# A change to a kernel

A Trainium2 kernel in Tile. Each change is traced through the code before it is run; then its result is given, and at the end why.

## The inputs

From the reference program:

~~~python
D_MODEL = 2048
BATCH = 1
SEQ = 256
DEPTH = 1
FOX_HEAD_DIM = 128
FOX_WIDTH = D_MODEL // 2
FOX_HEADS = FOX_WIDTH // FOX_HEAD_DIM
RWKV_HEAD_DIM = 64
RWKV_WIDTH = D_MODEL // 2
RWKV_HEADS = RWKV_WIDTH // RWKV_HEAD_DIM
DECAY_LORA = max(32, int(round(D_MODEL ** 0.5 * 1.8 / 32)) * 32)
AAA_LORA = max(32, int(round(D_MODEL ** 0.5 * 1.8 / 32)) * 32)
Q_BLOCK = 128
RMS_EPS = 1e-6
GN_EPS = 64e-5
L2_EPS = 1e-12
FOX_SIZES = (FOX_WIDTH, FOX_WIDTH, FOX_WIDTH, FOX_WIDTH, FOX_HEADS)
RWKV_SIZES = (RWKV_WIDTH, RWKV_WIDTH, RWKV_WIDTH, RWKV_WIDTH, DECAY_LORA, AAA_LORA)
FOX_COLS = sum(FOX_SIZES)
RWKV_COLS = sum(RWKV_SIZES)
IN_COLS = FOX_COLS + RWKV_COLS + 2 * D_MODEL
CHUNK = 64
EPS = 1e-6
CONV_WIDTH = 1024
CONV_K = 3
MLA_HEADS = 16
Q_LORA = 512
KV_LORA = 512
QK_NOPE = 128
QK_ROPE = 64
V_HEAD = 128
MLA_WIDTH = MLA_HEADS * V_HEAD
ROPE_THETA = 10000.0
MEM_TOKENS = 256
MEM_HEADS = 4
MEM_HEAD_DIM = 256
MEM_WIDTH = MEM_HEADS * MEM_HEAD_DIM
def setup_inputs(seed=0):
    out = dict(first_inputs(seed))
    for name, value in second_inputs(seed + 1).items():
        if name != "x":
            out[name + "_2"] = value
    return out
def setup_inputs(seed=0):
    import zlib
    import numpy as np
    out = dict(_drawn_inputs(seed))
    spreads = {}
    factors = {'rwkv_w2': 8.0,
     'rwkv_a0': 5.337,
     'rwkv_k_k': 4.762,
     'rwkv_k_a': 3.73,
     'rwkv_r_k': 4.365,
     'rwkv_ln_w': 4.186,
     'rwkv_ln_b': 8.0,
     'norm_g_2': 4.478,
     'mla_q_norm_g_2': 40.998,
     'mla_kv_norm_g_2': 50.559,
     'mla_qn_nope_g_2': 40.382,
     'mla_qn_rope_g_2': 58.968,
     'mla_kn_nope_g_2': 48.071,
     'mla_kn_rope_g_2': 61.665,
     'mem_norm_g_2': 36.639,
     'mem_qn_g_2': 42.091,
     'mem_kn_g_2': 46.526}
    for name, (base, spread) in spreads.items():
        noise = np.random.default_rng([zlib.crc32(name.encode()), seed]).standard_normal(out[name].shape)
        drawn = base * np.exp(spread * noise) if base else spread * noise
        out[name] = __import__('jax').numpy.asarray(drawn.astype(out[name].dtype))
    for name, factor in factors.items():
        out[name] = (out[name] * factor).astype(out[name].dtype)
    return out
~~~

## The kernel

This version passes the check below. Parts that the changes do not touch are left out, as marked.

~~~python
import math
from contextlib import ExitStack
import numpy as np
import concourse.bass as bass
import concourse.tile as tile
from concourse import mybir
from concourse._compat import with_exitstack
F32 = mybir.dt.float32
F32R = mybir.dt.float32r
I32 = mybir.dt.int32
AF = mybir.ActivationFunctionType
ALU = mybir.AluOpType
AX = mybir.AxisListType
PSUM = bass.MemoryType.PSUM
DRAM = bass.MemoryType.DRAM
NEG = -1.0e30
def _tiles(start, n):
    return [[(start + 128 * i, 128)] for i in range(n)]
def weight_groups():
    g = []
    def add(name, src, k, tiles, tm=False):
        g.append({"name": name, "src": src, "kt": k // 128, "tiles": tiles, "tm": tm})
# ... lines 23 to 50 left out
    def conv(b):
        for i, nm in enumerate(("cg", "cu", "cz", "cb")):
            add(f"{nm}{b}", w, 2048, _tiles((0, 2048, 3072, 1024)[i] + 512 * b, 4), tm=True)
    def heads(h):
        if h % 2 == 0:
            add(f"qr{h // 2}", "w_uq_2", 512,
                [[(192 * (8 * (h // 2) + 2 * i + e) + 128, 64) for e in range(2)] for i in range(4)], tm=True)
        add(f"qn{h}", "w_uq_2", 512, [[(192 * (4 * h + i), 128)] for i in range(4)], tm=True)
        add(f"kn{h}", "w_ukv_2", 512, [[(256 * (4 * h + i), 128)] for i in range(4)], tm=True)
        add(f"kv{h}", "w_ukv_2", 512, [[(256 * (4 * h + i) + 128, 128)] for i in range(4)], tm=True)
    def gated(gate, start, proj, src, k, j):
        add(f"{gate}{j}", w, 2048, _tiles(start + 512 * j, 4), tm=True)
        add(f"{proj}{j}", src, k, _tiles(512 * j, 4), tm=True)
# ... lines 64 to 109 left out
PARAMS = [
# ... lines 111 to 115 left out
PCOL = {}
# ... lines 117 to 120 left out
NPAR = _o
def pack_params(inp):
    def flat(n):
        return np.asarray(inp[n]).reshape(-1)
    mix = flat("rwkv_shift_mix")
    zeros = np.zeros(128, np.float32)
    def padded(v):
        return np.concatenate([v, zeros[:128 - len(v)]])
    fb = np.zeros(128, np.float32)
    fb[96:104] = flat("fox_forget_bias")
    v = {
# ... lines 132 to 137 left out
        "qr_g": np.tile(flat("mla_qn_rope_g_2"), 2), "kn_g": flat("mla_kn_nope_g_2"),
        "kr_g": np.tile(flat("mla_kn_rope_g_2"), 2), "mem_g": flat("mem_norm_g_2"),
# ... lines 140 to 145 left out
CONSTS = [("ident", 128), ("invf", 1), ("sgn", 1), ("rmask", 128), ("cmask", 256)]
CCOL = {}
# ... lines 148 to 151 left out
NCON = _o
NCON2 = CCOL["rmask"][0]
def make_consts():
# ... lines 155 to 162 left out
    v = {
        "ident": np.eye(128), "rmask": rmask * 1.0, "cmask": np.concatenate([np.zeros((128, 128)), causal], 1),
        "invf": np.tile(inv, 4)[:, None], "sgn": np.where(s < 32, -1.0, 1.0)[:, None]
# ... lines 166 to 170 left out
SELS = [("e64", 224), ("e128", 224), ("blk", 128), ("cen", 128), ("row", 8)]
SCOL = {}
# ... lines 173 to 176 left out
NSEL = _o
def make_selectors():
    p = np.arange(128)
    x = np.arange(224) - 96
    e64 = x[None, :] // 16 == p[:, None] // 64
    e128 = np.tile(x // 32 == 0, (128, 1))
    blk = (p[:, None] // 64) == (p[None, :] // 64)
    row = (p[:, None] % 32 == np.arange(8)[None, :]) & (p[:, None] < 64)
    return np.concatenate([e64, e128, blk, np.eye(128) - blk / 64.0, row], 1).astype(np.float32)
@with_exitstack
def hybrid_kernel(ctx: ExitStack, tc: tile.TileContext, io, out):
    nc = tc.nc
    TE, ACT, DVE, POOL = nc.tensor, nc.scalar, nc.vector, nc.gpsimd
    clock = {"pe": 0.0, "dve": 0.0, "act": 0.0}
    def fsz(ap):
        n = 1
        for s in ap.shape[1:]:
            n *= s
        return n
    def tt(o, a, b, op):
        clock["dve"] += CD + fsz(o) / 960.0
        DVE.tensor_tensor(out=o, in0=a, in1=b, op=op)
    def mul(o, a, b):
        tt(o, a, b, ALU.mult)
    def add(o, a, b):
        tt(o, a, b, ALU.add)
    def sub(o, a, b):
        tt(o, a, b, ALU.subtract)
    def ts(o, a, s1, op0, s2=None, op1=None):
        clock["dve"] += CD + fsz(o) / 1920.0
        if op1 is None:
            DVE.tensor_scalar(out=o, in0=a, scalar1=s1, scalar2=None, op0=op0)
        else:
            DVE.tensor_scalar(out=o, in0=a, scalar1=s1, scalar2=s2, op0=op0, op1=op1)
    def stt(o, a, s, b, op0, op1):
        clock["dve"] += CD + fsz(o) / 960.0
        DVE.scalar_tensor_tensor(out=o, in0=a, scalar=s, in1=b, op0=op0, op1=op1)
    def vcopy(o, a):
        clock["dve"] += CD + fsz(o) / 1920.0
        DVE.tensor_copy(o, a)
    def red(o, a, op):
        clock["dve"] += CD + fsz(a) / 960.0
        DVE.tensor_reduce(out=o, in_=a, axis=AX.X, op=op)
    def act(o, a, f, scale=1.0, bias=None, accum=None):
        clock["act"] += CA + fsz(o) / 1200.0
        kw = {}
        if bias is not None:
            kw["bias"] = bias
        if accum is not None:
            kw["accum_out"] = accum
        ACT.activation(out=o, in_=a, func=f, scale=scale, **kw)
    def acopy(o, a, scale=1.0):
        act(o, a, AF.Copy, scale=scale)
    def mm(o, l, r, start=True, stop=True):
        n = fsz(o)
        clock["pe"] += max(PEF + n / 2400.0, 0.109) if l.dtype == F32R else max(n / 600.0, fsz(l) / 1200.0)
        TE.matmul(o, lhsT=l, rhs=r, start=start, stop=stop)
    cpool = ctx.enter_context(tc.tile_pool(name="const", bufs=1))
    wpool = ctx.enter_context(tc.tile_pool(name="wts", bufs=4))
    apool = ctx.enter_context(tc.tile_pool(name="acts", bufs=NA4))
    spool = ctx.enter_context(tc.tile_pool(name="small", bufs=NB1))
    gpool = ctx.enter_context(tc.tile_pool(name="gps", bufs=5, space=PSUM))
    ppool = ctx.enter_context(tc.tile_pool(name="sps", bufs=3, space=PSUM))
    dpool = ctx.enter_context(tc.tile_pool(name="scr", bufs=1, space=DRAM))
    serial = [0]
    def nm(s):
        serial[0] += 1
        return f"{s}_{serial[0]}"
    def a4(name, dt=F32):
        return apool.tile([128, 4, 256], dt, name=nm(name), tag="a4")
    def b1(name, dt=F32, shape=(128, 256)):
        return spool.tile(list(shape), dt, name=nm(name), tag="b1")
    def b2(name, dt=F32):
        return spool.tile([128, 512], dt, name=nm(name), tag="b2", bufs=NB2)
    def ev(name, n=256):
        return spool.tile([128, 512], F32, name=nm(name), tag="ev", bufs=2)[:, :n]
    def tiny(name, n):
        return spool.tile([128, n], F32, name=nm(name), tag="tiny", bufs=8)
    def bank(name):
        return ppool.tile([128, 512], F32, name=nm(name), tag="s")
    par = cpool.tile([128, NPAR], F32, name="par")
    con = cpool.tile([128, NCON2], F32, name="con")
    con1 = cpool.tile([128, NCON - NCON2], F32, name="con1", tag="early_late2")
    xt = [a4("xt") for _ in range(4)]
    nc.scalar.dma_start(out=par, in_=io["params"])
    def pc(n, i=0, k=1, p0=0, p1=128):
        o = PCOL[n][0]
        return par[p0:p1, o + i:o + i + k]
    def cc(n, p0=0, p1=128, c0=0, c1=None):
        o, w = CCOL[n]
        t, o = (con, o) if o < NCON2 else (con1, o - NCON2)
        return t[p0:p1, o + c0:o + (w if c1 is None else c1)]
    def sel(n, c0, c1, p1=128):
        return conr[0:p1, SCOL[n] + c0:SCOL[n] + c1]
    conr = cpool.tile([128, NSEL], F32R, name="conr")
    ones_r = conr[:, SCOL["e128"] + 96:SCOL["e128"] + 97].to_broadcast([128, 128])
    one1 = cpool.tile([128, 1], F32, name="one1")
# ... lines 274 to 278 left out
    omm = cpool.tile([128, 34], F32, name="omm")
    hw0 = cpool.tile([128, 8], F32, name="hw0")
    ha0 = cpool.tile([128, 8], F32, name="ha0")
    ka2 = cpool.tile([128, 8], F32, name="ka2")
    oka = cpool.tile([128, 8], F32, name="oka")
    qns = cpool.tile([128, 2], F32, name="qns")
    mqs = cpool.tile([128, 2], F32, name="mqs")
    def derive_params():
        mu0 = PCOL["mu_r"][0]
        ts(omm, par[:, mu0:mu0 + 34], -1.0, ALU.mult, 1.0, ALU.add)
        ts(hw0, pc("w0", 0, 8), 0.5, ALU.mult)
        ts(ha0, pc("a0", 0, 8), 0.5, ALU.mult)
        ts(ka2, pc("k_a", 0, 8), 0.5, ALU.mult)
        ts(oka, pc("k_a", 0, 8), -0.5, ALU.mult, 1.0, ALU.add)
        ts(qns, par[:, PCOL["qn_g"][0]:PCOL["qn_g"][0] + 2], 192.0 ** -0.5, ALU.mult)
        ts(mqs, pc("mqn_g", 0, 2), 256.0 ** -0.5, ALU.mult)
    MU = {"r": ("mu_r", 0), "kr": ("mu_kr", 8), "vr": ("mu_vr", 16), "zb": ("mu_zb", 24), "wd": ("mu_wd", 32), "ad": ("mu_ad", 33)}
# ... lines 296 to 299 left out
    def block_at(i):
        if i >= 12:
            return i
        return 4 + 2 * (i // 3) + i % 3 - 1 if i % 3 else i // 3
    def half(p):
        return slice(512 * p, 512 * p + 512)
    def dma_to(n):
        while st["dma"] < min(n, nblk):
            i = st["dma"]
            j = block_at(i)
            raw_t[j] = wpool.tile([128, 1024], F32, name=nm("raw"), tag="raw", bufs=NRAW)
# ... lines 311 to 323 left out
    def conv_to(n):
        while st["conv"] < min(n, nblk):
# ... lines 326 to 328 left out
            hi_t[j] = wpool.tile([128, 1024], F32R, name=nm("whi"), tag="hi", bufs=NHI)
            lo_t[j] = wpool.tile([128, 1024], F32R, name=nm("wlo"), tag="lo", bufs=NHI)
# ... lines 331 to 334 left out
            st["conv"] += 1
            dma_to(i + 1 + NRAW)
    pace = {'m': MARGIN[0], 's': SLACK[0]}
    jobs = []
    class Job:
        def __init__(self, gen):
            self.gen, self.done, self.soft, self.ready = gen, False, False, 0.0
        def step(self):
            before = dict(clock)
            try:
                self.soft = next(self.gen) == SOFT
            except StopIteration:
                self.done = True
            for e in ("dve", "act"):
                if clock[e] > before[e]:
                    self.ready = max(self.ready, clock[e] + HOP)
        def waits(self):
            return self.done or (not self.soft and clock["pe"] < self.ready)
    forced = [False]
    def lag(n=LAG):
        t = clock["pe"] + n
        while clock["pe"] < t and not forced[0]:
            yield
    def spawn(gen, first=False):
        j = Job(gen)
        jobs.insert(0 if first else len(jobs), j)
        return j
    def finish(*js):
        forced[0] = True
        while any(not j.done for j in js):
            for j in js:
                if not j.done:
                    j.step()
        forced[0] = False
        jobs[:] = [j for j in jobs if not j.done]
    def busy():
        return max(clock["dve"], clock["act"]) > clock["pe"] + pace['m']
    def pump():
        for e in ("dve", "act"):
            clock[e] = max(clock[e], clock["pe"] - pace['s'])
        for j in list(jobs[:MAXJOBS]):
            for _ in range(NSTEP):
                if busy() or j.waits():
                    break
                j.step()
                if not j.soft:
                    break
        jobs[:] = [j for j in jobs if not j.done]
    def gemm(name, pairs, evac):
        e = byname[name]
        cols, per, kt, base, nt = e["cols"], e["per"], e["kt"], e["off"], len(e["tiles"])
# ... lines 386 to 388 left out
        for b0 in range(0, e["nb"], step):
            bl = list(range(base + b0, base + min(b0 + step, e["nb"])))
            conv_to(bl[-1] + 1)
            conv_to(bl[-1] + 1 + AHEAD)
            ks = [(b, i, (b - base) * per + i) for b in bl for i in range(per)]
            if acc is None:
                acc = [gpool.tile([128, 512], F32, name=nm(f"acc.{name}"), tag="g") for _ in range(2 if e["tm"] else nt)]
# ... lines 396 to 429 left out
    def tm4(t):
        return t.rearrange("p a b -> p (a b)").rearrange("p (t c) -> p t c", t=2)
# ... lines 432 to 463 left out
    def to_channels(x, dst, gain):
        for i in range(2):
            ps = bank("tc").rearrange("p (c t) -> p c t", c=2)
            for c in range(2):
                for t in range(2):
                    o = 256 * i + 128 * c
                    TE.transpose(ps[:, c, 128 * t:128 * t + 128], in_=x[:, t, o:o + 128], identity=cc("ident"))
                    clock["pe"] += 0.11
            yield
            for c in range(2):
                acopy(dst[:, 2 * i + c, :], ps[:, c, :], scale=gain(2 * i + c))
            yield
    def evac_rows(d, b, name):
        t4 = tm4(out4(name))
        d[b] = t4
        return lambda t, ps: acopy(t4[:, t, :], ps)
    def make_pair(q, x, pair):
        making[q, id(pair[0])] = spawn(to_pair(x, pair), True)
    def split(src, hi, lo):
        acopy(hi, src)
        sub(lo, src, hi.bitcast(F32))
    def mm2(o, l, hi, lo, start=True, stop=True):
        mm(o, l, hi, start=start, stop=False)
        mm(o, l, lo, start=False, stop=stop)
    def new_pair(name):
        return a4(name + "h", F32R), a4(name + "l", F32R)
    def claim(t):
        DVE.memset(t[:, 0, 0:1].bitcast(F32) if t.dtype != F32 else t[:, 0, 0:1], 0.0)
        return t
    def out4(name, dt=F32):
        return claim(a4(name, dt))
    def out_pair(name):
        return tuple(claim(t) for t in new_pair(name))
# ... lines 497 to 513 left out
    def run(gen):
        for _ in gen:
            pass
    def rs512(x, n=512):
        y, t, g = b2("rsy"), b2("rst"), b2("rsg")
        yield from rsqrt(x, y[:, :n], t[:, :n], g[:, :n])
        rs512.out = y[:, :n]
    def head_rs(sq, which, scale, eps, op=ALU.add):
# ... lines 522 to 533 left out
        d = dpool.tile([8, 256], F32, name=nm("hd"), tag="hd", bufs=4)
# ... lines 535 to 547 left out
    la2f = la2.rearrange("p a b -> p (a b)")
    dma_to(NRAW)
    def fold(sq, r, i):
        add(sq[:, 0:2, :], sq[:, 0:2, :], sq[:, 2:4, :])
        if i:
            add(r, r, sq[:, 0, :])
            add(r, r, sq[:, 1, :])
        else:
            add(r, sq[:, 0, :], sq[:, 1, :])
    def sumsq_start(tiles):
        ps = bank("ssq")
        r = b1("sqr")
        for i, x in enumerate(tiles):
            sq = a4("sq")
            act(sq, x, AF.Square)
            fold(sq, r, i)
            yield
        mm(ps[:, :256], ones, r)
        sumsq_start.out = ps[:, :256]
    def mean_rsqrt(ps, n, eps):
        ms = b1("ms")
        ts(ms, ps, 1.0 / n, ALU.mult, eps, ALU.add)
        y = b1("rsn")
        t, g = b1("t"), b1("g")
        yield from rsqrt(ms, y, t, g)
        mean_rsqrt.out = y
    def norm_pairs(tiles, gain, rs, name, pairs):
        for i, x in enumerate(tiles):
            f = a4("nf")
            for c in range(4):
                stt(f[:, c, :], x[:, c, :], gain(4 * i + c), rs, ALU.mult, ALU.mult)
            p = new_pair(name)
            split(f, p[0], p[1])
            pairs.append(p)
            yield
    xg = []
    r0 = b1("sqr")
    def start_tile(i):
        x = xt[i]
        p = new_pair("xg")
        xg.append(p)
        for cs in ((range(2), range(2, 4)) if i == 0 else (range(4),)):
            for c in cs:
                acopy(p[0][:, c, :], x[:, c, :], scale=pc("norm_gain", 4 * i + c))
            for c in cs:
                stt(p[1][:, c, :], x[:, c, :], pc("norm_gain", 4 * i + c), p[0].bitcast(F32)[:, c, :], ALU.mult,
                    ALU.subtract)
            if cs[0] == 0:
                conv_to(3 * i + 1)
    def start_squares(i):
        sq = a4("sq")
        act(sq, xt[i], AF.Square)
        fold(sq, r0, i)
    def halves():
        d = {}
        def f(c):
            if c // 2 not in d:
                d[c // 2] = ev("late", 512)
            return d[c // 2][:, 256 * (c % 2):256 * (c % 2) + 256]
        return f
    def shifted(dst, ps, key, c, p1=128, late=None):
        name, o = MU[key]
        acopy(dst, ps, scale=omm[0:p1, o + c:o + c + 1])
        if late is None:
            stt(dst[:, 1:256], ps[:, 0:255], pc(name, c, 1, 0, p1), dst[:, 1:256], ALU.mult, ALU.add)
        else:
            acopy(late[:, 0:255], ps[:, 0:255], scale=pc(name, c, 1, 0, p1))
            add(dst[:, 1:256], dst[:, 1:256], late[:, 0:255])
# ... lines 616 to 618 left out
    def evac_shift(key, b):
        t = out4(key)
        rkv[key, b] = t
        late = halves()
        def f(c, ps):
            shifted(t[:, c, :], ps, key, 4 * b + c, late=late(c))
        return f
    def evac_scaled(key, b):
        t, xs = out4(key), out4("xs")
        rkv[key, b] = t
        def f(c, ps):
            acopy(xs[:, c, :], ps)
            mul(xs[:, c, :], xs[:, c, :], rs)
            shifted(t[:, c, :], xs[:, c, :], key, 4 * b + c)
        return f
    acc_l = [bank("lora")[:, :256] for _ in range(2)]
    acc_r = [gpool.tile([128, 512], F32, name=nm("acc.r0"), tag="g")[:, :256] for _ in range(4)]
# ... lines 636 to 669 left out
    def start_job():
        yield from norm_pairs(xt, lambda c: pc("norm_gain", c), rs, "h", h)
        xt.clear()
    j0 = spawn(start_job())
    TH = [a4("TH") for _ in range(2)]
    TA = [a4("TA") for _ in range(2)]
    cneg = cpool.tile([128, 256], F32R, name="cneg", tag="early_late")
    ctm = cpool.tile([128, 16], F32, name="ctm")
# ... lines 678 to 729 left out
    YB = [None, None]
    def rwkv_job(b):
# ... lines 732 to 736 left out
        LW = a4("LW")
# ... lines 738 to 742 left out
        LC = a4("LC")
# ... lines 744 to 755 left out
        KK, SQ = a4("KK"), a4("SQ")
# ... lines 757 to 764 left out
        AR = [a4("AR").rearrange("p a b -> p (a b)").rearrange("p (u k s) -> p u k s", u=8, k=2) for _ in range(2)]
        BK = [a4("BK").rearrange("p a b -> p (a b)").rearrange("p (u k s) -> p u k s", u=8, k=2) for _ in range(2)]
# ... lines 767 to 773 left out
        AV = a4("AV")
# ... lines 775 to 799 left out
        BV = a4("BV")
# ... lines 801 to 810 left out
        BT = [a4("BT").rearrange("p a b -> p (a b)").rearrange("p (u k) -> p u k", u=8) for _ in range(2)]
        SV = [a4("SV").rearrange("p a b -> p (a b)").rearrange("p (u k s) -> p u k s", u=8, k=2) for _ in range(2)]
# ... lines 813 to 834 left out
        GG = []
        Ld = dpool.tile([2, 2, 16, 32, 32], F32, name=nm("Ld"), tag="Ld", bufs=2)
# ... lines 837 to 858 left out
        LB = flat(W1)[0:64, :].rearrange("p (s t) -> p s t", s=32)
        XB = flat(W2)[0:64, :].rearrange("p (t c) -> p t c", t=32)
        XT = flat(W2)[64:128, :].rearrange("p (c t) -> p c t", c=32)
# ... lines 862 to 864 left out
        YF = a4("YF").rearrange("p a b -> p (a b)").rearrange("p (u t) -> p u t", u=16)
        POOL.memset(YF, 0.0)
        yield from lag()
        for j in range(31):
            n, w = 31 - j, j + 1
            o = 512 * (j % 2)
            TM = flat(W3)[0:64, o:o + n * w].rearrange("p (i c) -> p i c", i=n)
# ... lines 872 to 876 left out
        Xd = dpool.tile([2, 2, 16, 32, 32], F32, name=nm("Xd"), tag="Xd", bufs=2)
        Yd = dpool.tile([2, 2, 16, 32, 32], F32, name=nm("Yd"), tag="Yd", bufs=2)
        POOL.dma_start(out=Xd.rearrange("a b u s t -> (a b u) (s t)"), in_=flat(W2)[0:64, :])
        POOL.dma_start(out=Yd.rearrange("a b u s t -> (a b u) (s t)"), in_=flat(W2)[64:128, :])
        XA = b2("XA").rearrange("p (u c) -> p u c", u=16)
# ... lines 882 to 898 left out
        UA = b2("UA").rearrange("p (u c) -> p u c", u=16)
# ... lines 900 to 917 left out
        ZL = a4("ZL").rearrange("p a b -> p (a b)").rearrange("p (u v) -> p u v", u=16)
# ... lines 919 to 928 left out
        S = None
        for c in range(4):
            u_of = lambda j: 4 * j + c
            Z = ZL[:, c:16:4, :]
# ... lines 933 to 972 left out
            if c < 3:
                S = b1("S").rearrange("p (j v) -> p j v", j=4)
# ... lines 975 to 984 left out
        CE, SQ = a4("CE"), a4("SQ")
# ... lines 986 to 1008 left out
    def evac_q(b):
        t = out4("fq")
        fq[b] = t
        return lambda c, ps: acopy(t[:, c, :], ps, scale=128.0 ** -0.5)
    def evac_copy(d, b, name):
        t = out4(name)
        d[b] = t
        return lambda c, ps: acopy(t[:, c, :], ps)
    def evac_tm(d, b, name):
        def f(t, ps):
            if t not in d:
                d[t] = a4(name).rearrange("p a b -> p (a b)")
            acopy(d[t][:, 512 * b:512 * b + 512], ps)
        return f
    def silu2(dst, ps):
        t = ev("th")
        act(t, ps, AF.Tanh, scale=0.5)
        stt(dst, t, 1.0, ps, ALU.add, ALU.mult)
    def evac_silu(d, b, name):
        t = out4(name)
        d[b] = t
        return lambda c, ps: silu2(t[:, c, :], ps)
# ... lines 1031 to 1044 left out
    def fox_job(b):
# ... lines 1046 to 1048 left out
        for i in range(4):
# ... lines 1050 to 1071 left out
            PT = b2("PT")
# ... lines 1073 to 1090 left out
    def rwkv_second():
        finish_inline = jr0
        while not finish_inline.done:
            yield
        yield from rwkv_job(1)
    jr1 = spawn(rwkv_second())
    jf, fzd = [], set()
    def evac_v(b):
        t4 = out4("fv").rearrange("p a b -> p (a b)")
        fv[b] = t4
        return lambda t, ps: acopy(t4[:, 512 * t:512 * t + 512], ps)
# ... lines 1102 to 1109 left out
    def evac_zb(b):
        t = out4("szb")
        szb[b] = t
        late = halves()
        def f(c, ps):
            d = b1("zb")
            shifted(d, ps, "zb", 4 * b + c, late=late(c))
            silu2(t[:, c, :], d)
        return f
    for b in range(2):
        gemm(f"zb{b}", h, evac_zb(b))
    def gate(d):
        g = tm4(out4("gate"))
        d["g"] = g
        return lambda t, ps: act(g[:, t, :], ps, AF.Tanh, scale=0.5)
    gt = {}
    MF = []
# ... lines 1127 to 1158 left out
        def evac_pr(t, ps, mf=MF[j], g=gb[j]):
            x = ev("pr", 512)
            stt(x, g[:, t, :], 1.0, ps, ALU.add, ALU.mult)
            add(mf[:, t, :], mf[:, t, :], x)
# ... lines 1163 to 1169 left out
    def mem_job():
        mt = []
        for i in range(4):
            t = a4("mt")
            POOL.dma_start(out=t, in_=io["memT"][:, 4 * i:4 * i + 4, :])
            mt.append(t)
        yield
        yield
        yield from sumsq_start(mt)
        yield from mean_rsqrt(sumsq_start.out, 2048.0, 1e-6)
        yield from norm_pairs(mt, lambda c: pc("mem_g", c), mean_rsqrt.out, "memn", memn)
# ... lines 1181 to 1186 left out
    def x1_sums(j, x):
        g = tm4(a4("x1g"))
        XG.append(g)
        for t in range(2):
            mul(g[:, t, :], x[:, t, :], fg[j // 2][:, j % 2, :])
            act(b2("sq1"), x[:, t, :], AF.Square, accum=sums[:, 0, t, j:j + 1])
            yield
            act(b2("sq2"), g[:, t, :], AF.Square, accum=sums[:, 1, t, j:j + 1])
        yield
# ... lines 1196 to 1200 left out
        def evac_x1(t, ps, x=x):
            stt(x[:, t, :], ps, 0.5, x[:, t, :], ALU.mult, ALU.add)
# ... lines 1203 to 1206 left out
    xbd = [dpool.tile([128, 2, 512], F32, name=nm("xbd")) for _ in range(4)]
# ... lines 1208 to 1236 left out
    def mem_norm(d, gain):
        for b in range(2):
            yield from tm_norm(d[b], 256, 1e-6)
            t = a4("mc")
            yield from to_channels(d[b], t, lambda c: gain(c % 2))
            d[b] = t
# ... lines 1243 to 1248 left out
    rope = cpool.tile([128, 2, 2, 2, 64], F32, name="rope")
# ... lines 1250 to 1283 left out
    def turn(x, i, n):
        v = x.rearrange("p t (n c) -> p t n c", c=64)
        b = a4("turn").rearrange("p a b -> p (a b)")[:, :128 * n].rearrange("p (t n c) -> p t n c", t=2, c=64)
        tab = lambda j: rope[:, i, j, :, :].unsqueeze(2).to_broadcast([128, 2, n, 64])
        mul(b, v, tab(1))
        mul(v, v, tab(0))
        yield
        sub(v[:, :, :, 0:32], v[:, :, :, 0:32], b[:, :, :, 32:64])
        add(v[:, :, :, 32:64], v[:, :, :, 32:64], b[:, :, :, 0:32])
        yield
# ... lines 1294 to 1296 left out
    def latent_job(d, gain, name):
        x = d[0]
        yield from tm_norm(x, 512, 1e-6)
        p = new_pair(name)
        lat[name] = [p]
        yield from to_pair(x, p, lambda c: pc(gain, c))
    KRh = cpool.tile([128, 256], F32R, name="KRh", tag="early_late")
    KRl2 = cpool.tile([128, 2, 256], F32R, name="KRl", tag="early_late2")
# ... lines 1305 to 1363 left out
        def evac_cz(t, ps):
            act(z[:, t, :], ps, AF.Tanh, scale=0.5)
            stt(z[:, t, :], z[:, t, :], 1.0, ps, ALU.add, ALU.mult)
        gemm(f"cz{b}", h2, evac_cz)
        p = out_pair("oc")
        oc.append(p)
        def evac_cb(t, ps):
            finish(jc)
            mul(g[:, t, :], g[:, t, :], ps)
            stt(g[:, t, :], z[:, t, :], 0.5, g[:, t, :], ALU.mult, ALU.mult)
        gemm(f"cb{b}", h2, evac_cb)
        make_pair(b, g, p)
    lo = {}
    qr, qn, kn, kv = {}, {}, {}, {}
    def mla_job(g):
        qt, kt_, o = a4("qc"), a4("kc"), a4("mo")
        lo[g] = o
        for x, t, gain in ((qn[g], qt, qns[:, 0:1]), (kn[g], kt_, pc("kn_g"))):
            yield from tm_norm(x, 128, 1e-6)
            yield from to_channels(x, t, lambda c: gain)
        for i in range(4):
            hd = 4 * g + i
            q, k = qt[:, i, :], kt_[:, i, :]
            qro = qr[hd // 8][hd % 2][:, (hd % 8) // 2, :]
            ps = bank("ls")
            outs = [ps[:, 0:128], ps[:, 128:384]]
            for t, w in enumerate(outs):
                mm(w, q[:, 128 * t:128 * t + 128], k[:, 0:128 + 128 * t], start=t == 0, stop=False)
            for t, w in enumerate(outs):
                for x in (KRh, KRl[hd % 2]):
                    mm(w, qro[:, 128 * t:128 * t + 128], x[:, 0:128 + 128 * t], start=False, stop=t == 1 and x is not KRh)
            yield
            DVE.memset(ps[0:64, 64:128], NEG)
            DVE.memset(ps[0:64, 320:384], NEG)
            clock["dve"] += 0.5
            sm = b2("sm")
            parts = [sm[:, 0:128], sm[:, 128:384]]
            yield from softmax_rows([ps[:, 0:128], ps[:, 128:384]], parts, None)
            pt = bank("lpt")
            for j in range(3):
                TE.transpose(pt[:, 128 * j:128 * j + 128], in_=sm[:, 128 * j:128 * j + 128], identity=cc("ident"))
                clock["pe"] += 0.11
            yield
            PT = b2("PT")
            acopy(PT[:, 0:384], pt[:, 0:384])
            yield
            po = bank("lpo")
            v0, v1 = kv[g][:, 128 * i:128 * i + 128], kv[g][:, 512 + 128 * i:640 + 128 * i]
            mm(po[:, 0:128], v0, PT[:, 0:128])
            mm(po[:, 128:256], v0, PT[:, 128:256], start=True, stop=False)
            mm(po[:, 128:256], v1, PT[:, 256:384], start=False, stop=True)
            yield
            acopy(o[:, i, :], po[:, 0:256])
        del qn[g], kn[g], kv[g]
    jq = {}
    def q_rope_all(g):
        x = qr.pop(g)
        yield from tm_norm(x, 64, 1e-6)
        yield from turn(x, 0, 8)
        both = [a4("qro", F32R) for _ in range(2)]
        for i in range(2):
            ps = bank("tc").rearrange("p (c t) -> p c t", c=2)
            for c in range(2):
                for t in range(2):
                    o = 256 * i + 128 * c
                    TE.transpose(ps[:, c, 128 * t:128 * t + 128], in_=x[:, t, o:o + 128], identity=cc("ident"))
                    clock["pe"] += 0.11
            yield
            cs = slice(2 * i, 2 * i + 2)
            for e in range(2):
                p, o = slice(64 * e, 64 * e + 64), slice(64 - 64 * e, 128 - 64 * e)
                acopy(both[e][p, cs, :], ps[p, :, :])
                sub(both[e][o, cs, :], ps[p, :, :], both[e][p, cs, :].bitcast(F32))
            yield
        qr[g] = both
    def mla_seq(g, after):
        while any(not j.done for j in after):
            yield
        yield from mla_job(g)
    prev = []
    def head_groups(g):
        if g % 2 == 0:
            gemm(f"qr{g // 2}", lat["cq"], evac_rows(qr, g // 2, "qr"))
            jq[g // 2] = spawn(q_rope_all(g // 2))
        gemm(f"qn{g}", lat["cq"], evac_rows(qn, g, "qn"))
        gemm(f"kn{g}", lat["ckv"], evac_rows(kn, g, "kn"))
        t4 = out4("kv").rearrange("p a b -> p (a b)")
        kv[g] = t4
        gemm(f"kv{g}", lat["ckv"], lambda t, ps: acopy(t4[:, 512 * t:512 * t + 512], ps))
        prev.append(spawn(mla_seq(g, [jq[g // 2]] + prev[-1:])))
    mq, szm, om = {}, {}, []
    def mem_attn():
        yield from mem_norm(mq, lambda c: mqs[:, c:c + 1])
        for b in range(2):
            p = new_pair("om")
            for e in range(2):
                hd = 2 * b + e
                ps = bank("ms")
                for t in range(2):
                    for c in range(2):
                        mm(ps[:, 256 * t:256 * t + 256], mq[b][:, 2 * e + c, 128 * t:128 * t + 128], mk[b][:, 2 * e + c, :],
                           start=c == 0, stop=c == 1)
                    yield
                sm = b2("msm")
                parts = [sm[:, 0:256], sm[:, 256:512]]
                yield from softmax_rows([ps[:, 0:256], ps[:, 256:512]], parts, None)
                pt = bank("mpt")
                for mt in range(2):
                    for t in range(2):
                        o = 256 * mt + 128 * t
                        TE.transpose(pt[:, o:o + 128], in_=sm[:, 256 * t + 128 * mt:256 * t + 128 * mt + 128],
                                     identity=cc("ident"))
                        clock["pe"] += 0.11
                yield
                PT = b2("mPT")
                acopy(PT, pt)
                yield
                po = bank("mpo")
                for c in range(2):
                    for mt in range(2):
                        mm(po[:, 256 * c:256 * c + 256], mv[mt][:, 256 * hd + 128 * c:256 * hd + 128 * c + 128],
                           PT[:, 256 * mt:256 * mt + 256], start=mt == 0, stop=mt == 1)
                    yield
                of = b2("mof").rearrange("p (a b) -> p a b", a=2)
                cs = slice(2 * e, 2 * e + 2)
                stt(of, po.rearrange("p (a b) -> p a b", a=2), 0.5, szm[b][:, cs, :], ALU.mult, ALU.mult)
                split(of, p[0][:, cs, :], p[1][:, cs, :])
                yield
            om.append(p)
    MG = []
    def evac_gated(j):
        if j == len(MG):
            m0 = tm4(out4("mg"))
            MG.append(m0)
            return lambda t, ps: stt(m0[:, t, :], gt["g"][:, t, :], 1.0, ps, ALU.add, ALU.mult)
        mg = MG[j]
        def f(t, ps):
            x = ev("ga", 512)
            stt(x, gt["g"][:, t, :], 1.0, ps, ALU.add, ALU.mult)
            add(mg[:, t, :], mg[:, t, :], x)
        return f
    for b in range(2):
        gemm(f"mq{b}", h2, evac_rows(mq, b, "mq"))
    for b in range(2):
        gemm(f"mz{b}", h2, evac_silu(szm, b, "szm"))
    finish(*jl2)
    finish(*jk)
    ja = spawn(mem_attn())
    head_groups(0)
    conv_groups(0)
    head_groups(1)
    conv_groups(1)
    finish(ja)
    mq.clear(), mk.clear(), mv.clear(), szm.clear()
    for j in range(4):
        gemm(f"gm{j}", h2, gate(gt))
        gemm(f"mo{j}", om, evac_gated(j))
        if j == 0:
            head_groups(2)
    om.clear()
    for j in range(4):
        gemm(f"gc{j}", h2, gate(gt))
        gemm(f"co{j}", oc, evac_gated(j))
        if j == 0:
            head_groups(3)
            lat.clear()
    oc.clear()
    finish(*prev)
    ol = []
    for j in range(4):
        p = out_pair("ol")
        ol.append(p)
        def evac_lz(c, ps, p=p, j=j):
            t = b1("lz")
            silu2(t, ps)
            stt(t, t, 0.5, lo[j][:, c, :], ALU.mult, ALU.mult)
            split(t, p[0][:, c, :], p[1][:, c, :])
        gemm(f"lz{j}", h2, evac_lz)
    lo.clear()
    mg = []
    for j in range(4):
        gemm(f"gl{j}", h2, gate(gt))
        p = out_pair("mg")
        mg.append(p)
        gemm(f"lo{j}", ol, evac_gated(j))
        make_pair(j, MG[j], p)
    MG.clear()
    ol.clear()
    h2.clear()
    def evac_out(j):
        x = tm4(a4("xo"))
        nc.gpsimd.dma_start(out=x, in_=xbd[j])
        def f(t, ps):
            stt(x[:, t, :], ps, 0.5, x[:, t, :], ALU.mult, ALU.add)
            nc.sync.dma_start(out=out[128 * t:128 * t + 128, 512 * j:512 * j + 512], in_=x[:, t, :])
        return f
    for j in range(4):
        gemm(f"w2{j}", mg, evac_out(j))
NWARM = 5
MAGIC = 12582912.0
TWO_PI = (6.28125, 0.0019350051879882812, 3.0199159819567e-07)
NA4, NB1, NB2 = 32, 7, 5
NRAW, NHI, AHEAD = 4, 4, 3
MARGIN, SLACK = (1.5, 0), (1.5, 1)
MAXJOBS, NSTEP = 3, 6
CD, CA, PEF = 0.15, 0.17, 0.0133
LAG, HOP = 5, 1.5
SOFT = 1
def kernel(**inputs):
    import concourse.bacc as bacc
    from concourse.bass_utils import run_bass_kernel_spmd
    a = {k: np.asarray(v) for k, v in inputs.items()}
    def channel_major(v):
        return np.ascontiguousarray(v.reshape(256, 16, 128).transpose(2, 1, 0))
    arrays = {
        "xT": channel_major(a["x"]),
        "xtm": np.ascontiguousarray(a["x"].reshape(2, 128, 4, 512).transpose(1, 2, 0, 3)),
        "fng": np.ascontiguousarray(np.broadcast_to(a["final_norm_gain"].reshape(1, 2048), (128, 2048))),
        "cwt": np.ascontiguousarray(np.broadcast_to(
            a["conv_w_2"].reshape(3, 2, 512).transpose(1, 0, 2)[None], (128, 2, 3, 512))),
        "memT": channel_major(a["mem_2"]),
        "pos": np.ascontiguousarray(a["positions_2"].reshape(2, 128).T),
        "ropeg": np.ascontiguousarray(np.broadcast_to(np.stack(
            [a["mla_qn_rope_g_2"].reshape(64), a["mla_kn_rope_g_2"].reshape(64),
             np.tile(np.power(10000.0, -np.arange(32) / 32).astype(np.float32), 2)])[None], (128, 3, 64))),
        "params": pack_params(a),
        "consts": make_consts(),
        "selectors": make_selectors(),
        "w2": np.ascontiguousarray(a["rwkv_w2"].reshape(96, 1024)),
        "a2": np.ascontiguousarray(a["rwkv_a2"].reshape(96, 1024)),
        "W": pack_weights(a),
    }
    nc = bacc.Bacc("TRN2", target_bir_lowering=False, num_devices=1)
    io = {n: nc.dram_tensor(f"in_{n}", v.shape, mybir.dt.from_np(v.dtype), kind="ExternalInput").ap()
          for n, v in arrays.items()}
    out = nc.dram_tensor("out_tm", (256, 2048), F32, kind="ExternalOutput").ap()
    with tile.TileContext(nc, schedule_with_timeline_sim=True) as tc:
        hybrid_kernel(tc, io, out)
    r = run_bass_kernel_spmd(nc, [{f"in_{n}": v for n, v in arrays.items()}], core_ids=[0])
    return np.asarray(r.results[0]["out_tm"]).reshape(1, 256, 2048)
~~~

## The check

Each version is built for the chip and then run in the instruction-level simulator with its race detector on. The run must end, and the outputs must be finite and agree with the reference within bounds. A version can fail by a data race, a semaphore race, a deadlock, NaN or inf, wrong values, a read of memory that it has not written, or a refusal by the build. The simulator fills memory that was never written with NaN and refuses most reads of bytes that still belong to an earlier tile. Tile gives a tile its slot at its first write; tiles of one tag take their slots in the order in which the code first writes them, while other ready work may be reordered; a deadlock over slots is found when the kernel is built. The race detector takes semaphore waits and drains, with what follows from them, as order. Queue order serves between TensorE's matmuls and transposes, except in the row-tile case below; on another engine it does not order a compute instruction's write after an earlier compute instruction's read, whatever the distance. It also counts as data races, when nothing orders them, two engines on one PSUM bank and 32-partition quadrant, reads included; two matmuls from different row tiles of one tiling mode into one bank and quadrant; and two Pool instructions in which different Q7 cores both read or both write the same 16 partitions, the cores being counted from each operand's start partition. A wait on an engine's compute instruction covers its earlier compute instructions. Most reads of SBUF or PSUM bytes last written under another tensor's name are refused, padding included.

## Change 1, to the kernel above

~~~diff
--- before.py
+++ after.py
@@ -1562,8 +1562,8 @@
 NWARM = 5
 MAGIC = 12582912.0
 TWO_PI = (6.28125, 0.0019350051879882812, 3.0199159819567e-07)
-NA4, NB1, NB2 = 32, 7, 5
-NRAW, NHI, AHEAD = 4, 4, 3
+NA4, NB1, NB2 = 31, 7, 5
+NRAW, NHI, AHEAD = 3, 5, 4
 MARGIN, SLACK = (1.5, 0), (1.5, 1)
 MAXJOBS, NSTEP = 3, 6
 CD, CA, PEF = 0.15, 0.17, 0.0133
~~~

### Trace

1. The diff is one hunk. `NA4` goes 32 to 31: slots of tag "a4". `NRAW` 4 to 3: slots of tag "raw", and the lookahead `dma_to(i + 1 + NRAW)`. `NHI` 4 to 5: slots of tags "hi" and "lo". `AHEAD` 3 to 4: `conv_to(bl[-1] + 1 + AHEAD)`. `NB1`, `NB2`, PSUM pools, shapes and operands stay.

2. Space. An a4 tile is [128, 4, 256] F32, 4096 bytes per partition; raw, hi and lo are [128, 1024] at 4 bytes, also 4096. Before: 32 + 4 + 4 + 4 = 44 slots, 180224 bytes. After: 31 + 3 + 5 + 5 = 44 slots, 180224 bytes. Growth is zero, and the Trainium skill's SBUF page gives about 208 KiB usable, a limit the unchanged total already met. No refusal for space follows.

3. Raw ring. Does the prefetch overrun three slots? At start, `dma_to(NRAW)` loads stream indices 0, 1, 2. Converting i = 0 ends in `dma_to(4)`, which adds index 3. Its slot is that of index 0, read by the conversion issued just before. In the middle, i = 100 asks for indices up to 103, and 103 reuses the slot of 100. At the end `min(n, nblk)` caps the request. Each new raw tile waits only on a conversion already written in the code, so no cycle arises here.

4. `block_at` permutes the first twelve: indices 0, 1, 2, 3, 4, 5 give blocks 0, 4, 5, 1, 6, 7. Both `dma_to` and the dictionaries go by the permuted j. It holds no ring-size constant, so three raw slots and five hi slots keep the order.

5. Hi and lo ring. For a trip with one block b, `conv_to(b + 1)` then `conv_to(b + 5)` leaves b to b + 4 converted: five tiles in five slots. Previously b to b + 3 sat in four. The step is on a line left out. If a trip takes two blocks, b to b + 5 are requested, six tiles in five slots; the sixth conversion waits for the matmuls on b. Those need b, already converted, and an accumulator, not the sixth tile. With other ready work free to move, that wait resolves.

6. Could the extra lookahead read a block early or late? `conv_to` fills `hi_t[j]` in sequence, and the first call guarantees the needed block. Conversion also advances the model clocks through its copies, so `pump` may place job steps elsewhere. Each job keeps its own steps in order and is held by `finish`, the `.done` loops and `fzd` until its inputs are written, so placement likely alters slot order, not values.

7. A4 slots shrink by one. Does a required live set exceed 31? Take the second layer during `head_groups(2)`: `h2` 8, `lat` 4, `om` 4, `oc` 4, `lo` 2, `MG` 1, gate 1, making 24. `qr` 1, `qn`, `kn`, `kv` make 28. `turn` makes 29 and then goes; the two `qro` tiles make 30 with `qr` alive, and 29 after it dies. In `mla_job` `qc` replaces `qn` and `kc` replaces `kn` after a peak of 30, and `mo` settles the set at 30.

8. `MG[1]` to `MG[3]` claims come in the following gemms. If one is reached at 31 or more, it waits for `kv`, `qc`, `kc`. Once `mo` is written, the attention steps that free these use already written a4 tiles and rotating b2 and PSUM tiles, none waiting on `MG`. At `MG[3]` with that head group drained the set is 8 + 4 + 4 + 4 + 3 + 4 + 1 = 28. The claim gets a slot.

9. `head_groups(3)`: `om` is gone; `h2` 8, `lat` 4, `oc` 4, `MG` 4, gate 1, `lo` 3, `qro` 2, then three row tiles: 29. After the last `lat` reader this falls to 25. Next, `ol` 8, `lo` 4, `MG` 4, `h2` 8: 24. In the last part `mg` 8, `MG` 4, `ol` 8, `h2` 8, gate 1 is 29. These fit.

10. Memory attention: `h2` 8, `lat` 4, `mk` and `mv` 4, `mq` 2, `szm` 2 make 20; `qro` 2 and the first head group's four make 26, and `om` up to 4 makes 30. Convolution tiles on top rely on jobs releasing. `conv_groups` and `conv_job` are partly left out, so this peak is not closed in full.

11. The RWKV job is the least visible: `h` 8, `rkv`, `TH`, `TA`, and AR, BK, BT, SV in pairs with AV, BV, YF, ZL beside Fox tiles. The lifetimes lie in lines left out; no total can be formed.

12. Weighing: space balances exactly, rings keep their relations, and the visible a4 peaks stay within 31 or wait on work able to finish. The riskiest access is an a4 first write in the RWKV phase, whose closing lines are unseen; a slot deadlock there is the main alternative. Of what is printed, line `dma_to(i + 1 + NRAW)` closes the raw ring. A pass is the likelier forecast.

Verdict before the run: it passes the check (chance of passing: 56 in 100).

### Result

The version passed the check.

## Why change 1 passed

A near version was refused by the build:

~~~text
ValueError: Not enough space for pool "small" with 21.5 kb per partition, max_allocated=0 in MemoryType.SB. There was 18.40625 kb per partition left
  Pool allocated at kernel.py:237
  line 1601, in kernel: hybrid_kernel(tc, io, out)
~~~

From that version to this one:

~~~diff
--- before.py
+++ after.py
@@ -1564,5 +1564,5 @@
 TWO_PI = (6.28125, 0.0019350051879882812, 3.0199159819567e-07)
 NA4, NB1, NB2 = 31, 7, 5
-NRAW, NHI, AHEAD = 4, 5, 4
+NRAW, NHI, AHEAD = 3, 5, 4
 MARGIN, SLACK = (1.5, 0), (1.5, 1)
 MAXJOBS, NSTEP = 3, 6
~~~

The decisive rule comes from the message: a pool must fit in the bytes per partition left after the pools opened before it. In the code, "const", "wts" and "acts" precede "small", so a larger weight ring or activation ring takes space from "small".

The printed tags of "small" agree with its 21.5 kb: seven b1 slots of 1 KiB, five b2 of 2 and two ev of 2 make 21, which leaves 0.5 KiB for the eight tiny slots, whose widths are not printed.

One slot of a4, raw, hi or lo is 4 KiB per partition. The near version kept `NRAW` at 4 with `NHI` at 5 and `NA4` at 31: 31 + 4 + 5 + 5 = 45 slots. That left 18.40625 kb, a shortfall of 3.09375.

The line `NRAW, NHI, AHEAD = 3, 5, 4` removes one raw slot and returns 4 KiB. That leaves 22.40625 kb, so "small" fits with 0.90625 to spare. The total is 44 slots, the same as in the kernel before the change (32 + 4 + 4 + 4).

The smaller raw ring stays consistent because the lookahead is `dma_to(i + 1 + NRAW)`, issued after the conversion of i: index i + 3 takes the slot of index i.

On a chip. No chip run of this version is shown, and a pass in the simulator leaves that open.

The trace in hindsight. The forecast was right. Step 2 decided it, by counting 44 slots on both sides, and step 3 closed the raw ring.

One count is false. Step 8 says "the set is 8 + 4 + 4 + 4 + 3 + 4 + 1 = 28", which omits the two `qro` tiles made at group 2 and still needed by `head_groups(3)`; the set is 30, still within 31.

Steps 5, 10 and 11 rested partly on left-out lines. The pass settles their doubt for this build: 31 a4 slots cause no slot deadlock in the RWKV phase or in the memory and convolution phase. The exact peaks there remain uncounted.

To carry over. When ring depths are traded between pools, convert every changed count to bytes, with `NHI` counted twice for hi and lo, and compare the sum with what the last pool needs. Then check that each lookahead constant follows its ring.
